# A change to a kernel

A Trainium2 kernel in Tile. Each change is traced through the code before it is run; then its result is given, and at the end why.

## The inputs

From the reference program:

~~~python
D_MODEL = 1024
BATCH = 1
SEQ = 512
DEPTH = 1
GRID_W = 64
CTX_LEN = 256
N_MIX_GROUPS = 4
D_GROUP = D_MODEL // N_MIX_GROUPS
D_MIX = N_MIX_GROUPS * D_GROUP
A_HEADS = 4
A_QK = 32
A_V = D_GROUP // A_HEADS
Q_BLOCK = 128
ROPE_BASE = 10000.0
B_HEADS = 4
B_DIM = D_GROUP // B_HEADS
WIN_R = 8
WIN_C = 16
POOL_SIZES = (2, 4, 8, 16)
POOL_CH = D_GROUP // len(POOL_SIZES)
HY_CH = D_GROUP
HY_ORDER = 2
HY_SHORT = 3
HY_BANDS = 16
HY_EMB = 1 + 2 * HY_BANDS
HY_HIDDEN = 64
HY_SIN_FREQ = 1.0
HY_MIN_DECAY = math.log(1e-2) / 1.5
HY_MAX_DECAY = math.log(1e-2) / 0.3
D_IN = 2 * A_HEADS * 2 * A_QK + A_HEADS * A_V + 3 * B_HEADS * B_DIM + D_GROUP + (HY_ORDER + 1) * HY_CH
N_EXPERTS = 16
N_EXPERT_GROUPS = 4
TOPK_GROUPS = 1
TOP_K = 2
D_EXPERT = 512
EPS = 1e-6
F32 = jnp.float32
DEPTH_2 = 2
N_META = 16
BLOCK = 128
META_PAD = BLOCK - N_META
RMS_EPS = 1e-6
NEG_INF = -1e30
LRU_WIDTH = D_MODEL // 2
LRU_HEADS = 8
LRU_BLOCK_W = LRU_WIDTH // LRU_HEADS
CONV_W = 4
LRU_C = 8.0
def setup_inputs(seed=0):
    out = dict(first_inputs(seed))
    for name, value in second_inputs(seed + 1).items():
        if name != "x":
            out[name + "_2"] = value
    return out
def setup_inputs(seed=0):
    import zlib
    import numpy as np
    out = dict(_drawn_inputs(seed))
    spreads = {}
    factors = {'a_lambda': 8.0,
     'b_rpb': 8.0,
     'mix_norm_ab_2': 3.708,
     'lru_b_a_2': 44.077,
     'lru_b_i_2': 32.54,
     'q_norm_2': 8.0,
     'k_norm_2': 8.0,
     'attn_sinks_2': 200.0,
     'mix_norm_ret_2': 75.863,
     'lru_conv_b_2': 4.927,
     'ffn_norm_2': 8.0}
    for name, (base, spread) in spreads.items():
        noise = np.random.default_rng([zlib.crc32(name.encode()), seed]).standard_normal(out[name].shape)
        drawn = base * np.exp(spread * noise) if base else spread * noise
        out[name] = jnp.asarray(drawn.astype(out[name].dtype))
    for name, factor in factors.items():
        out[name] = (out[name] * factor).astype(out[name].dtype)
    return out
~~~

## The kernel

This version passes the check below. Parts that the changes do not touch are left out, as marked.

~~~python
import itertools
import math
from contextlib import ExitStack
import numpy as np
import concourse.bass as bass
import concourse.tile as tile
from concourse import mybir
P = 128
def f32(a):
    return np.ascontiguousarray(a, dtype=np.float32)
SMALLS = [("ada_b", 48), ("n1g", 8), ("n2g", 8), ("fing", 8), ("pscale", 2), ("hsw", 18), ("hsb", 6),
          ("hskip", 4), ("subln", 1), ("fb1", 1), ("fb2", 1), ("rb", 16), ("alam", 128), ("mnab", 8),
          ("ffng", 16), ("mnret", 8), ("cw", 16), ("cb", 4), ("ba", 4), ("bi", 4), ("lam", 4), ("qn", 1),
          ("kn", 1), ("sinks", 8)]
OFF, _o = {}, 0
for _n, _w in SMALLS:
    OFF[_n] = (_o, _o + _w)
    _o += _w
NSM = _o
NT = 528
SWA_ORDER = [0, 4, 1, 5, 2, 6, 3, 7]
def cols(v, n):
    return np.asarray(v).reshape(n, P).T
def bc(v):
    v = np.asarray(v).reshape(-1)
    return np.broadcast_to(v[None], (P, v.size))
def chunks(w, width):
    w = np.asarray(w)
    k, m = w.shape
    kt = k // P
    return w.reshape(kt, P, m // width, width).transpose(2, 1, 0, 3).reshape(m // width, P, kt * width)
def host_layout(I):
    I = {k: np.asarray(v) for k, v in I.items()}
    d = {}
    sm = {
# ... lines 36 to 40 left out
        "subln": np.tile(I["a_subln_g"][0], 2)[:, None], "fb1": np.tile(I["hy_f_b1"][0], 2)[:, None],
        "fb2": np.tile(I["hy_f_b2"][0], 2)[:, None], "rb": bc(I["router_b"]), "alam": bc(I["a_lambda"][0]),
# ... lines 43 to 47 left out
        "lam": cols(I["lru_lambda_2"][0], 4), "qn": np.tile(I["q_norm_2"][0], 2)[:, None],
        "kn": np.tile(I["k_norm_2"][0], 2)[:, None], "sinks": bc(I["attn_sinks_2"][0]),
# ... lines 50 to 69 left out
    T = np.zeros((2, 64, 4, 16, 64), np.float32)
# ... lines 71 to 106 left out
    for l in range(2):
        W = I["ffn_w_gu_2"][l]
        gg, uu = chunks(W[:, :2816], P), chunks(W[:, 2816:], P)
        gu.append(np.stack([gg, uu], axis=1))
        D = I["ffn_w_down_2"][l].reshape(2, 11, P, 8, P).transpose(0, 3, 2, 1, 4).reshape(16, P, 11 * P)
# ... lines 112 to 115 left out
def rope_tab(npos, rot, theta):
    half = rot // 2
    inv = np.power(np.float32(theta), -np.arange(half, dtype=np.float32) / np.float32(half)).astype(np.float32)
    ang = (np.arange(npos, dtype=np.float32)[:, None] * inv[None]).astype(np.float32).astype(np.float64)
    return np.cos(ang), np.sin(ang)
def consts():
# ... lines 122 to 124 left out
    U = np.triu(np.ones((P, P)), 1)
    PA = np.zeros((P, P))
# ... lines 127 to 134 left out
    maskB = np.tile(np.where(inw, 0.0, -1e30), (2, 1))
# ... lines 136 to 142 left out
    cand_e = np.broadcast_to(np.tile(np.arange(16), 3)[None], (P, 48))
    cand_q = np.broadcast_to(np.repeat(np.arange(1, 4), 16)[None], (P, 48))
    tok = np.arange(P)[:, None] + 128 * np.arange(4)[None]
    PB = np.zeros((P, P))
# ... lines 147 to 180 left out
    co = np.tile(np.concatenate([co, co]), (4, 1))
    si = np.tile(np.concatenate([si, si]), (4, 1))
# ... lines 183 to 187 left out
    L = 512
# ... lines 189 to 198 left out
    C, S = np.cos(fa), -np.sin(fa)
# ... lines 200 to 204 left out
    CN = C[:, :128].copy()
# ... lines 206 to 223 left out
    C2, S2 = np.tile(C2, (2, 1)), np.tile(S2, (2, 1))
# ... lines 225 to 227 left out
    T = np.zeros((4, P, NT))
# ... lines 229 to 243 left out
AF = mybir.ActivationFunctionType
ALU = mybir.AluOpType
X = mybir.AxisListType.X
PSUM = bass.MemoryType.PSUM
DRAM = bass.MemoryType.DRAM
EPS = 1e-6
class Bld:
    def __init__(self, tc, A, coff):
        self.tc, self.nc, self.A, self.coff = tc, tc.nc, A, coff
        self.n = 0
    def nm(self, s):
        self.n += 1
        return f"{s}_{self.n}"
    def t(self, pool, shape, dt=F32, tag=None, bufs=None):
        kw = {}
        if bufs is not None:
            kw["bufs"] = bufs
        return pool.tile(shape, dt, name=self.nm(tag or "t"), tag=tag, **kw)
    def split(self, hi, lo, src, lo_eng=None, hi_eng=None):
        nc = self.nc
        if hi_eng is None:
            nc.scalar.copy(hi, src)
        else:
            hi_eng.tensor_copy(hi, src)
        (lo_eng or nc.vector).tensor_tensor(lo, src, hi.bitcast(F32), op=ALU.subtract)
    def mm3(self, out, terms):
        nc = self.nc
        n = len(terms)
        for i, (lh, ll, rh, rl) in enumerate(terms):
            nc.tensor.matmul(out, lh, rh, start=i == 0, stop=False)
            nc.tensor.matmul(out, lh, rl, start=False, stop=False)
            nc.tensor.matmul(out, ll, rh, start=False, stop=i == n - 1)
    def rsqrt_small(self, pool, ssq, n, inv_n, eps=EPS):
        nc = self.nc
        v = self.t(pool, [P, n], tag="rs_v", bufs=2)
        nc.vector.tensor_scalar(v, ssq, inv_n, eps, op0=ALU.mult, op1=ALU.add)
        r = self.t(pool, [P, n], tag="rs_r", bufs=4)
        nc.gpsimd.tensor_tensor(r, v, self.mhalf[:, :n], op=ALU.pow)
        return r
def load_split(b, ring, src, width=1024, lo_eng=None, raw=None):
    nc = b.nc
    if raw is None:
        raw = b.t(ring, [P, b.ringw], tag="raw")
    hi = b.t(ring, [P, b.ringw], F32R, tag="whi", bufs=b.ringhl)
    lo = b.t(ring, [P, b.ringw], F32R, tag="wlo", bufs=b.ringhl)
    nc.sync.dma_start(raw[:, :width], src)
    b.split(hi[:, :width], lo[:, :width], raw[:, :width], lo_eng=lo_eng)
    return hi, lo
def block1_start(b, pool, ps):
    nc, tc, A = b.nc, b.tc, b.A
    sm, ident = b.smv, b.ident
    V, S_, G, T_ = nc.vector, nc.scalar, nc.gpsimd, nc.tensor
# ... lines 296 to 301 left out
    SC, SH = b.t(pool, [P, 8, 2], tag="SC"), b.t(pool, [P, 8, 2], tag="SH")
# ... lines 303 to 346 left out
def hyena_small(b, pool, ps):
    nc, A = b.nc, b.A
    sm = b.smv
    V, S_, G, T_ = nc.vector, nc.scalar, nc.gpsimd, nc.tensor
# ... lines 351 to 362 left out
    MAGIC = 1.5 * 2.0 ** 23
    PI_LO = 2 * math.pi - 6.28125
    for w, src, dst, bias in ((w1, zT, h1, "fb1"), (w2, h1, h2[0:64], "fb2")):
# ... lines 366 to 374 left out
        S_.activation(dst, xs, AF.Sin)
    sF = [b.t(p_, [P, 4, 512], F32R, tag=t_) for p_, t_ in ((b.mixp, "mixAB"), (b.mixp, "xs"))]
    dF = [b.t(pool, [P, 4, 512], F32R, tag=f"dF{i}") for i in range(2)]
    for t_ in range(4):
        h3 = b.t(pool, [P, 4, 256], tag="h3")
        for o in range(2):
            p_ = fm()
            T_.matmul(p_, h2[:, 128 * t_:128 * t_ + 128], w3[:, 512 * o:512 * o + 512], start=True, stop=True)
            dc = dec[:, t_:t_ + 1, :].broadcast_to([P, 2, 256])
            V.tensor_tensor(h3[:, 2 * o:2 * o + 2], p_.rearrange("p (a n) -> p a n", a=2), dc, op=ALU.mult)
        if t_ == 0:
            sqa = b.t(pool, [P, 4, 256], tag="fsa")
            S_.activation(sqa, h3, AF.Square)
# ... lines 388 to 393 left out
        s3, e3 = s_.rearrange("p (o n) -> p o n", o=2), e_.rearrange("p (o n) -> p o n", o=2)
        if t_ == 0:
            V.scalar_tensor_tensor(s3, hv[:, :, 1], b.c0("m0"), hv[:, :, 0], op0=ALU.mult, op1=ALU.add)
        else:
            G.tensor_tensor(s3, hv[:, :, 1], hv[:, :, 0], op=ALU.add)
        V.tensor_tensor(e3, hv[:, :, 0], hv[:, :, 1], op=ALU.subtract)
        b.split(sF[0][:, t_], sF[1][:, t_], s_)
        b.split(dF[0][:, t_], dF[1][:, t_], e_)
    return sF, dF, sqa
def hyena_spectra(b, pool, ps, sF, dF, sqa):
    nc, A = b.nc, b.A
    V, S_, T_ = nc.vector, nc.scalar, nc.tensor
# ... lines 406 to 409 left out
    R = b.t(pool, [P, 512], tag="fR")
    S_.activation(R, pn, AF.Sqrt, bias=b.eps)
    V.reciprocal(R, R)
    K = b.Kd = b.t(b.dram, [2, 4, P, 768], tag="Kd")
    wf = b.c0("wf")
    def put(p_, f, at):
        o = b.t(pool, [P, 512], tag="fout", bufs=2)
        V.scalar_tensor_tensor(o, p_, wf[:, f:f + 1], R, op0=ALU.mult, op1=ALU.mult)
        for a in at:
            nc.scalar.dma_start(K[:, f, :, 256 * a:256 * a + 256].rearrange("o p n -> p o n"),
                                o.rearrange("p (o n) -> p o n", o=2))
    for m, (src, dst) in enumerate(((sF, (0, 2)), (dF, (1,)))):
        w = []
        for kk in range(2):
            raw = b.t(b.ring, [P, 1024], tag="raw")
            nc.sync.dma_start(raw, A["dft"][2 * m + kk])
            tags = [["h3", "fsq", "fsa", "dec"][2 * kk + i] if m == 0 else "xin" for i in range(2)]
            hl = [b.t(pool, [P, 1024], F32R, tag=t_, bufs=6 if m else 1) for t_ in tags]
            b.split(hl[0], hl[1], raw)
            w.append(hl)
# ... lines 430 to 444 left out
def ada_rest(b):
    nc, A = b.nc, b.A
    mod = b.mod = b.t(b.pers1, [P, 32], tag="mod")
    cb = b.t(b.mixp, [P, 1024], tag="mixP")
    nc.sync.dma_start(cb, A["cc"][0:1, :].broadcast_to([P, 1024]))
    nc.scalar.activation(cb, cb, AF.Silu)
    raw = b.t(b.mixp, [P, 2, 1024], tag="mixAB")
    for k in range(32):
        w = raw[:, k % 2]
        nc.sync.dma_start(w, A["ada"][k])
        nc.vector.scalar_tensor_tensor(w, w, 1.0, cb, op0=ALU.mult, op1=ALU.mult, accum_out=mod[:, k:k + 1])
    nc.vector.tensor_tensor(mod, mod, b.smv("ada_b", 16, 32), op=ALU.add)
def fm(b, w, src, n):
    ps = b.mm()
    hi, lo = w
    b.mm3(ps[:, :n], [(hi[:, 128 * k:128 * k + 128], lo[:, 128 * k:128 * k + 128], src[0][:, k], src[1][:, k])
                      for k in range(8)])
    return ps
def tm(b, g, vh, vl):
    T_ = b.nc.tensor
# ... lines 465 to 483 left out
BSEQ = ("c",0,1,2,"c","c",3)
class Attn:
    def __init__(self, b, pool):
        self.b, self.pool = b, pool
    def softmax_e(self, ps):
        b, nc, pool = self.b, self.b.nc, self.pool
        m = b.t(pool, [P, 1], tag="m", bufs=4)
        nc.vector.tensor_reduce(m, ps[:, :768], axis=X, op=ALU.max, negate=True)
        e = b.t(pool, [P, 768], tag="e", bufs=4)
        s = b.t(pool, [P, 1], tag="s", bufs=6)
        nc.scalar.activation(e, ps[:, :768], AF.Exp, bias=m, accum_out=s)
        return e, s
    def tiles(self):
        b, pool = self.b, self.pool
        return ([b.t(pool, [P, 3, 256], F32R, tag="ath", bufs=3) for _ in range(2)],
                [b.t(pool, [P, 3, 256], F32R, tag="atl", bufs=3) for _ in range(2)])
    def put(self, a, ath, atl, qi):
        b = self.b
        for k2 in range(2):
            ps = b.tp()
            for j in range(3):
                k = 3 * k2 + j
                b.nc.tensor.transpose(ps[:, 128 * j:128 * j + 128], a[:, 128 * k:128 * k + 128], b.ident)
            src = ps[:, :384].rearrange("p (k q) -> p k q", k=3)
            d = slice(128 * qi, 128 * qi + 128)
            b.split(ath[k2][:, :, d], atl[k2][:, :, d], src)
    def av(self, v, pair, ath, atl):
        b = self.b
        ps = b.at()
        b.mm3(ps[:, :256], [(v[0][:, k, 128 * pair:128 * pair + 128], v[1][:, k, 128 * pair:128 * pair + 128],
                             ath[k // 3][:, k % 3, :], atl[k // 3][:, k % 3, :]) for k in range(6)])
        return ps
def block1_mix(b, dbg):
    nc, tc, A = b.nc, b.tc, b.A
    c0, sm, ident, pp = b.c0, b.smv, b.ident, b.pers1
    V, S_, G, T_ = nc.vector, nc.scalar, nc.gpsimd, nc.tensor
    ring = b.ring
    rest, outer = ExitStack(), ExitStack()
    hlp = rest.enter_context(tc.tile_pool(name="hl", bufs=1, side="right", reuse_waits="tile"))
    b.hl = hl = [b.t(hlp, [P, 8, 512], F32R, tag=f"hl{i}") for i in range(2)]
    hcx = ExitStack()
    hcp = hcx.enter_context(tc.tile_pool(name="hc", bufs=1, side="right", reuse_waits="tile"))
    b.hc = hc = [b.t(hcp, [P, 8, 256], F32R, tag=f"hc{i}") for i in range(2)]
    with tc.tile_pool(name="start", bufs=1, reuse_waits="tile") as pool, \
            tc.tile_pool(name="psS", bufs=1, space=PSUM, reuse_waits="tile") as ps:
        block1_start(b, pool, ps)
    psB = outer.enter_context(tc.tile_pool(name="psB", bufs=1, space=PSUM, reuse_waits="tile"))
    b.sc = lambda: b.t(psB, [P, 1024], tag="sc", bufs=2)
    b.at = b.tp = lambda: b.t(psB, [P, 512], tag="tp", bufs=2)
    resB = outer.enter_context(tc.tile_pool(name="resB", bufs=1, reuse_waits="tile"))
    shared = outer.enter_context(tc.tile_pool(name="attn", bufs=1, reuse_waits="tile"))
    at = Attn(b, shared)
    a1x, a2x = ExitStack(), ExitStack()
    a1 = a1x.enter_context(tc.tile_pool(name="attnA", bufs=1, reuse_waits="tile"))
    ropeA = b.t(a1, [P, 2, 512], tag="rope")
    nc.sync.dma_start(ropeA, A["ropeA"].rearrange("p (a n) -> p a n", a=2))
    def rope_q(ps, scale):
        u = b.t(a1, [P, 528], tag="ru")[:, :512]
        S_.activation(u, ps, AF.Copy, scale=scale)
        a = b.t(a1, [P, 528], tag="ra")[:, :512]
        V.scalar_tensor_tensor(a, ps, scale, ropeA[:, 0], op0=ALU.mult, op1=ALU.mult)
        p2 = b.at()
        T_.matmul(p2, c0("PA"), u, start=True, stop=True)
        s = b.t(a1, [P, 528], tag="rsn")[:, :512]
        V.tensor_tensor(s, p2, ropeA[:, 1], op=ALU.mult)
        G.tensor_tensor(a, a, s, op=ALU.add)
        return a
    def q_A(g):
        qr = rope_q(fm(b, load_split(b, ring, A["w_fm"][g], lo_eng=G), hl, 512), 32.0 ** -0.5)
        if g == 0:
            q = [b.t(a1, [P, 512], F32R, tag=f"qA{i}") for i in range(2)]
        else:
            q = [b.t(resB, [P, 2, 512], F32R, tag=f"qB{i}")[:, 0] for i in range(2)]
        b.split(q[0], q[1], qr)
        return q
# ... lines 559 to 584 left out
    a2 = a2x.enter_context(tc.tile_pool(name="attnA2", bufs=1, reuse_waits="tile"))
# ... lines 586 to 599 left out
    for g in range(2):
# ... lines 601 to 641 left out
        ps = b.at()
        T_.matmul(ps, c0("blk"), sq, start=True, stop=True)
        R = b.t(a1, [P, 528], tag="ra")[:, :512]
        S_.activation(R, ps, AF.Sqrt, bias=b.eps)
# ... lines 646 to 649 left out
        ps = fm(b, load_split(b, ring, A["w_fm"][10 + j], lo_eng=G), hl, 512)
        o = xs[:, j]
        w = lambda i: sm("hsw", 6 * i + j)
        S_.activation(o, ps, AF.Identity, bias=sm("hsb", j), scale=w(1))
# ... lines 654 to 657 left out
        ps = fm(b, load_split(b, ring, A["w_fm"][4 + g], lo_eng=G), hl, 512)
# ... lines 659 to 665 left out
    bp = bpx.enter_context(tc.tile_pool(name="attnB", bufs=1, reuse_waits="tile"))
# ... lines 667 to 698 left out
    with tc.tile_pool(name="conv", bufs=1, side="right", reuse_waits="tile") as pool:
# ... lines 700 to 707 left out
def pool_mix(b, pool, mixP):
    nc, A = b.nc, b.A
    S_, G = nc.scalar, nc.gpsimd
# ... lines 711 to 714 left out
        ps = fm(b, load_split(b, b.ring, A["w_fm"][8 + i]), b.hl, 512)
# ... lines 716 to 733 left out
def pool_out(b, pw, mixP):
    for i in range(2):
        ps = b.mm()
        b.nc.tensor.matmul(ps, pw[:, 128 * i:128 * i + 128], mixP[:, i], start=True, stop=True)
        b.nc.scalar.activation(mixP[:, i], ps, AF.Copy, scale=b.smv("pscale", i))
def hyena_conv(b, pool, xs):
    nc, tc, A = b.nc, b.tc, b.A
    sm, ident = b.smv, b.ident
    V, S_, G, T_ = nc.vector, nc.scalar, nc.gpsimd, nc.tensor
    CS = []
    for m in range(2):
        d = b.t(pool, [P, 2, 4, 512], F32R, tag=f"CS{m}")
        for kk in range(2):
            raw = b.t(b.ring, [P, 1024], tag="raw")
            nc.sync.dma_start(raw, A["dft"][2 * m + kk])
            r2 = raw.rearrange("p (a n) -> p a n", a=2)
            b.split(d[:, 0, 2 * kk:2 * kk + 2], d[:, 1, 2 * kk:2 * kk + 2], r2)
        CS.append(d)
    raw = b.t(b.ring, [P, 1024], tag="raw")
    nc.sync.dma_start(raw, A["dft"][4])
    FM = b.t(pool, [P, 2, 1024], F32R, tag="FM")
    b.split(FM[:, 0], FM[:, 1], raw)
    yield
    def longconv(src, order):
        vt = [b.t(pool, [P, 4, 256], F32R, tag=f"vt{i}") for i in range(2)]
        for t_ in range(4):
            ps = b.mm()
            for i in range(2):
                T_.transpose(ps[:, 128 * i:128 * i + 128], src[i][:, 128 * t_:128 * t_ + 128], ident)
            b.split(vt[0][:, t_], vt[1][:, t_], ps[:, :256])
        Y = [b.t(pool, [P, 4, 512], F32R, tag=f"Y{i}") for i in range(2)]
        for f in range(4):
            Kt = b.t(pool, [P, 768], tag="Kt", bufs=2)
            nc.sync.dma_start(Kt, b.Kd[order, f])
            ps = b.mm()
            for m in range(2):
                def lh(i, k):
                    if m == 1 and f == 0:
                        return FM[:, i, 128 * k:128 * k + 128]
                    return CS[m][:, i, k, 128 * f:128 * f + 128]
                b.mm3(ps[:, 256 * m:256 * m + 256], [(lh(0, k), lh(1, k), vt[0][:, k], vt[1][:, k]) for k in range(4)])
            t1, t2 = b.t(pool, [P, 512], tag="ct1", bufs=2), b.t(pool, [P, 512], tag="ct2")
            V.tensor_tensor(t1, ps, Kt[:, 0:512], op=ALU.mult)
            V.tensor_tensor(t2, ps, Kt[:, 256:768], op=ALU.mult)
            G.tensor_tensor(t1[:, :256], t1[:, :256], t1[:, 256:], op=ALU.subtract)
            G.tensor_tensor(t1[:, 256:], t2[:, :256], t2[:, 256:], op=ALU.add)
            b.split(Y[0][:, f], Y[1][:, f], t1)
        out = []
        for i in range(2):
            ps = b.mm()
            terms = []
            for m in range(2):
                for f in range(4):
                    r = [FM[:, j, 512:] if (m == 1 and f == 0) else CS[m][:, j, f] for j in range(2)]
                    w = slice(256 * m + 128 * i, 256 * m + 128 * i + 128)
                    terms.append((Y[0][:, f, w], Y[1][:, f, w], r[0], r[1]))
            b.mm3(ps, terms)
            t1 = b.t(pool, [P, 512], tag="ct1", bufs=2)
            V.scalar_tensor_tensor(t1, src[i], sm("hskip", 2 * order + i), ps, op0=ALU.mult, op1=ALU.add)
            out.append(t1)
        return out
    y = longconv([xs[:, 4], xs[:, 5]], 0)
    for i in range(2):
        G.tensor_tensor(xs[:, i], xs[:, i], y[i], op=ALU.mult)
    yield
    y = longconv([xs[:, 0], xs[:, 1]], 1)
    for i in range(2):
        G.tensor_tensor(xs[:, 2 + i], xs[:, 2 + i], y[i], op=ALU.mult)
RAW2, HL2 = 14, 5
ZAT = 4
SPARE = 6
def gather(b, x, gid):
    b.nc.gpsimd.indirect_dma_start(out=x, out_offset=None, in_=b.hl2d, in_offset=bass.IndirectOffsetOnAxis(ap=gid, axis=0),
                                   bounds_check=511, oob_is_err=False)
    return x
def block1_out(b, x2p, dbg):
    nc, tc, A = b.nc, b.tc, b.A
    c0, sm, ident, pp = b.c0, b.smv, b.ident, b.pers1
    V, S_, G, T_ = nc.vector, nc.scalar, nc.gpsimd, nc.tensor
    b.hl2d = b.t(b.dram, [512, 1024], tag="hl2d")
    b.yd = b.t(b.dram, [1024, 1024], tag="yd")
    b.tab = b.t(b.dram, [8192, 2], I32, tag="tab")
    with ExitStack() as es:
        pool = es.enter_context(tc.tile_pool(name="wo", bufs=1, reuse_waits="tile"))
        ps = es.enter_context(tc.tile_pool(name="psW", bufs=1, space=PSUM, reuse_waits="tile"))
        mm = lambda: b.t(ps, [P, 512], tag="wmm", bufs=2)
        sp = lambda: b.t(ps, [P, 512], tag="wsm", bufs=2)
        tp = lambda: b.t(ps, [P, 512], tag="wtp", bufs=2)
        mx = [None] * 8
        for ks, src, (lp, tag) in (((4, 5), [b.mixP[:, 0], b.mixP[:, 1]], (pool, "ml")), ((6, 7), b.mixH, (b.mixp, "mixP")),
                                   ((0, 1, 2, 3), [b.mixAB[:, k] for k in range(4)], (b.mixp, "xs"))):
            ml = b.t(lp, [P, len(ks), 512], F32R, tag=tag)
            for i, k in enumerate(ks):
                mx[k] = (b.t(pool, [P, 512], F32R, tag=f"mx{k}"), ml[:, i])
                b.split(*mx[k], src[i])
        xl2 = b.xl2 = b.t(x2p, [P, 8, 512], tag="xl2")
        zt = b.t(pool, [P, 64, 2], I32, tag="zt")
        G.memset(zt[:, :, 0], 4096)
        G.memset(zt[:, :, 1], 0)
        nc.gpsimd.dma_start(b.tab.rearrange("(p n) o -> p (n o)", p=P), zt.rearrange("p n o -> p (n o)"))
        ent = b.t(pool, [P, 4, 2, 2], I32, tag="ent")
        nc.gpsimd.dma_start(ent[:, :, :, 0], A["tokid"].rearrange("p (t j) -> p t j", j=2))
        rw = b.t(pool, [P, P], tag="rw")
        nc.gpsimd.dma_start(rw, A["rw"])
        g1, sh2, g2 = b.mod[:, 0:8], b.mod[:, 8:16], b.mod[:, 24:32]
        b.g2 = g2
        A2 = b.t(pool, [P, 8], tag="A2")
        V.scalar_tensor_tensor(A2, b.mod[:, 16:24], 1.0, sm("n2g"), op0=ALU.add, op1=ALU.mult)
        cps = sp()
        shrow = b.t(pool, [P, 1024], tag="shrow")
        for h in range(2):
            p2 = tp()
            for k in range(4 * h, 4 * h + 4):
                sb = b.t(pool, [P, P], tag="shb", bufs=4)
                V.tensor_scalar(sb, b.ones, sh2[:, k:k + 1], None, op0=ALU.mult)
                T_.matmul(cps[:, :16], sb, rw[:, 16 * k:16 * k + 16], start=k == 0, stop=k == 7)
                T_.matmul(p2[:, 128 * (k % 4):128 * (k % 4) + 128], sb, ident, start=True, stop=True)
            S_.copy(shrow[:, 512 * h:512 * h + 512], p2)
        c16 = b.t(pool, [P, 16], tag="c16")
        S_.copy(c16, cps[:, :16])
        io = b.t(pool, [P, P], tag="io")
        V.tensor_tensor_scan(io, b.ones, b.ones, -1.0, op0=ALU.mult, op1=ALU.add)
        val = b.t(pool, [P, 4, 2, 3], tag="val")
        for e in range(2):
            V.tensor_scalar(val[:, :, e, 0], c0("tok"), -4096.0, None, op0=ALU.add)
        z = b.t(pool, [P, 512], tag="z")
        G.memset(z, 0.0)
        u = b.t(pool, [P, 8, 512], tag="uT")
        ssq = b.t(pool, [P, 512], tag="ssq")
        lgp = b.t(ps, [P, 512], tag="lgp")
        for f in range(8):
            w = load_split(b, b.ring, A["w_out"][f])
            p_ = mm()
            b.mm3(p_, [(w[0][:, 128 * k:128 * k + 128], w[1][:, 128 * k:128 * k + 128], mx[k][0], mx[k][1])
                       for k in (4, 5, 6, 7, 0, 1, 2, 3)])
            xr = b.t(pool, [P, 512], tag="xr", bufs=3)
            nc.scalar.dma_start(xr, A["xT"][f])
            V.scalar_tensor_tensor(xl2[:, f], p_, g1[:, f:f + 1], xr, op0=ALU.mult, op1=ALU.add)
            S_.activation(u[:, f], xl2[:, f], AF.Copy, scale=A2[:, f:f + 1])
            T_.matmul(lgp[:16], rw[:, 16 * f:16 * f + 16], u[:, f], start=f == 0, stop=f == 7)
            if f == 0:
# ... lines 875 to 908 left out
        for t in range(4):
            for h in range(2):
                p2 = (tp, mm)[h]()
                hs = slice(512 * h, 512 * h + 512)
                r = hr[:, t, hs] if t < 2 else b.t(pool, [P, 512], tag=f"mx{2 * t + h}")
                for j in range(4):
                    T_.transpose(p2[:, 128 * j:128 * j + 128], u[:, 4 * h + j, 128 * t:128 * t + 128], ident)
                with tc.issue_after(ex.ins):
                    S_.activation(r, p2, AF.Copy, scale=r4[:, t:t + 1])
                G.tensor_tensor(r, r, shrow[:, hs], op=ALU.add)
                nc.sync.dma_start(b.hl2d[128 * t:128 * t + 128, hs], r)
        red(s, e, ALU.add)
        V.reciprocal(s, s)
# ... lines 922 to 975 left out
        for e in range(2):
# ... lines 977 to 979 left out
            for t in range(4):
                D = b.t(pool, [P, P], tag="shb", bufs=4)
# ... lines 982 to 1016 left out
def block1_moe(b, dbg):
    nc, tc, A = b.nc, b.tc, b.A
    c0, sm, ident, pp = b.c0, b.smv, b.ident, b.pers1
    V, S_, G, T_ = nc.vector, nc.scalar, nc.gpsimd, nc.tensor
    def expert(pool, ps, xe, gid, ent, weights, keep=None, halves=False):
# ... lines 1022 to 1030 left out
        for i in range(8):
# ... lines 1032 to 1039 left out
            if i in (0, 1, 4):
                yield
        hs = b.t(pool, [P, 512], tag="hs", bufs=2)
        S_.activation(hs, hh[0], AF.Silu)
        V.tensor_tensor(hs, hs, hh[1], op=ALU.mult)
        yield
        p2 = b.t(ps, [P, 512], tag="tp", bufs=2)
        for j in range(4):
            T_.transpose(p2[:, 128 * j:128 * j + 128], hs[:, 128 * j:128 * j + 128], ident)
        th, tl = b.t(pool, [P, 4, P], F32R, tag="th", bufs=2), b.t(pool, [P, 4, P], F32R, tag="tlo", bufs=2)
        b.split(th, tl, p2.rearrange("p (a n) -> p a n", a=4))
        yield
        acc = [b.t(ps, [P, 512], tag="y", bufs=2) for _ in range(2)]
        def product(k, w, h):
            for x_, w_ in ((th, w[0]), (th, w[1]), (tl, w[0])):
                for h_ in h:
                    T_.matmul(acc[h_], x_[:, k], w_[:, 512 * h_:512 * h_ + 512], start=k == 0 and x_ is th and w_ is w[0],
                              stop=k == 3 and x_ is tl)
# ... lines 1058 to 1066 left out
        if keep is None:
            y = b.t(pool, [P, 1024], tag="yo", bufs=2)
            for h in range(2):
                S_.activation(y[:, 512 * h:512 * h + 512], acc[h], AF.Copy, scale=g)
# ... lines 1071 to 1073 left out
            return
        yh, yl, oh = keep()
        gf = b.t(b.x2p, [P, 1], tag="gf", bufs=2)
        G.tensor_copy(gf, gid)
        G.tensor_scalar(oh, b.tok1, gf, None, op0=ALU.is_equal)
        for h in range(2):
            hs_ = slice(512 * h, 512 * h + 512)
            S_.activation(yh[:, hs_], acc[h], AF.Copy, scale=g)
            V.scalar_tensor_tensor(yl[:, hs_], acc[h], g, yh[:, hs_].bitcast(F32), op0=ALU.mult, op1=ALU.subtract)
        yield
    def run(jobs, between=None):
        now = None
        for job in itertools.chain(jobs, [None]):
            nxt = job and job()
            if nxt is None and between:
                between()
            for n in (now, nxt, now, nxt, now, nxt, now):
                if n:
                    next(n)
            now = nxt
    def collect(ys, y1, ps):
        for t in range(4):
            for j, y in enumerate((ys[t], y1[t % 2])):
                nc.sync.dma_start(y, b.yd[512 * j + 128 * t:512 * j + 128 * t + 128])
            (V if t % 2 else G).tensor_tensor(ys[t], ys[t], y1[t % 2], op=ALU.add)
        for f in range(8):
            p2 = b.t(ps, [P, 512], tag="tp", bufs=2)
            for t in range(4):
                T_.transpose(p2[:, 128 * t:128 * t + 128], ys[t][:, 128 * f:128 * f + 128], ident)
            V.scalar_tensor_tensor(b.xl2[:, f], p2, b.g2[:, f:f + 1], b.xl2[:, f], op0=ALU.mult, op1=ALU.add)
    def fetch_ids(gid, code):
        f = b.t(b.pers1, [P, 16], I32, tag="gidf", bufs=2)[:, :gid.shape[1]]
        G.tensor_scalar(f, code, 512.0, -512.0, op0=ALU.is_ge, op1=ALU.mult)
        G.tensor_tensor(gid, f, code, op=ALU.add)
    def extra(pool, ps, xe, j, raw, keep=None):
        sj = b.t(pool, [P, 48], tag="x_s", bufs=2)
        V.scalar_tensor_tensor(sj, b.pos, float(j + 1), b.fl, op0=ALU.is_equal, op1=ALU.mult)
        eq = b.t(pool, [P, 2], tag="x_eq", bufs=2)
        jk = b.t(pool, [P, 48], tag="x_j", bufs=2)
        V.scalar_tensor_tensor(jk, sj, 1.0, c0("cand_e"), op0=ALU.mult, op1=ALU.mult, accum_out=eq[:, 0:1])
        V.scalar_tensor_tensor(jk, sj, 1.0, c0("cand_q"), op0=ALU.mult, op1=ALU.mult, accum_out=eq[:, 1:2])
        a = b.t(pool, [P, 1], tag="x_a", bufs=2)
        V.scalar_tensor_tensor(a, c0("pcol"), 16.0, eq[:, 0:1], op0=ALU.mult, op1=ALU.add)
        ri = b.t(pool, [P, 1], I32, tag="x_ri", bufs=2)
        V.scalar_tensor_tensor(ri, eq[:, 1:2], 2048.0, a, op0=ALU.mult, op1=ALU.add)
        wb = b.t(pool, [P, 1], tag="x_wb", bufs=2)
        V.scalar_tensor_tensor(wb, eq[:, 0:1], 1536.0, c0("pcol"), op0=ALU.mult, op1=ALU.add)
        wi = b.t(pool, [P, 12], I32, tag="x_wi", bufs=2)
        V.tensor_scalar(wi, c0("io16")[:, :12], 128.0, wb, op0=ALU.mult, op1=ALU.add)
        ent = b.t(pool, [P, 2], I32, tag="x_ids", bufs=2)
        G.indirect_dma_start(out=ent, out_offset=None, in_=b.tab, in_offset=bass.IndirectOffsetOnAxis(ap=ri, axis=0))
        gid = b.t(pool, [P, 1], I32, tag="x_gid", bufs=2)
        fetch_ids(gid, ent[:, 0:1])
        def weights(c):
            w = raw()
            hi = b.t(ring, [P, b.ringw], F32R, tag="whi", bufs=b.ringhl)
            lo = b.t(ring, [P, b.ringw], F32R, tag="wlo", bufs=b.ringhl)
            G.indirect_dma_start(out=w, out_offset=None, in_=A["moe"],
                                 in_offset=bass.IndirectOffsetOnAxis(ap=wi[:, c:c + 1], axis=0))
            b.split(hi, lo, w)
            return hi, lo
        return expert(pool, ps, gather(b, xe, gid), gid, ent, weights, keep)
    ring = b.ring2
    with ExitStack() as ph:
        pool = ph.enter_context(tc.tile_pool(name="moe", bufs=1, reuse_waits="tile"))
        ps = ph.enter_context(tc.tile_pool(name="psM", bufs=2, space=PSUM, reuse_waits="tile"))
        b.tok1 = b.t(pool, [P, 512], tag="tok1")
        V.tensor_tensor_scan(b.tok1, b.ones[:, 0:1].broadcast_to([P, 512]), b.ones[:, 0:1].broadcast_to([P, 512]), -1.0,
                             op0=ALU.mult, op1=ALU.add)
        ents = b.t(pool, [P, 16, 2], I32, tag="ents")
        nc.gpsimd.dma_start(ents, b.tab[0:2048].rearrange("(p e) o -> p e o", e=16))
        gids = b.t(pool, [P, 16], I32, tag="gids")
        fetch_ids(gids, ents[:, :, 0])
        xs = b.t(b.mixp, [P, 3, 1024], tag="xs")
        mixP = b.t(b.mixp, [P, 1024], tag="mixP")
        spare = lambda: b.t(pool, [P, 1024], tag="sp", bufs=SPARE)
        fromring = lambda: b.t(ring, [P, b.ringw], tag="raw")
        slots = itertools.cycle([fromring] * RAW2 + [lambda: mixP, lambda: xs[:, 0], lambda: xs[:, 1], lambda: xs[:, 2]]
                                + [spare] * SPARE)
        raw = lambda: next(slots)()
        moe = A["moe"].rearrange("(e c p) n -> e c p n", c=12, p=P)
        job = lambda e: (gids[:, e:e + 1], ents[:, e])
        def plain(e, i):
            gid, ent = (b.gid01[e], b.ent01[e]) if e < 2 else job(e)
            xe = b.hr[:, i % 2]
            if e > 1:
                gather(b, xe, gid)
            return expert(pool, ps, xe, gid, ent, lambda c: load_split(b, ring, moe[e, c], lo_eng=G if e and c % 3 == 2 else None,
                                                                       raw=raw()))
        with tc.manual_schedule(engines={mybir.EngineType.PE}):
            run([lambda e=e: plain(e, e) for e in range(8)] + [lambda: extra(pool, ps, b.hr[:, 0], 0, raw)]
                + [lambda e=e: plain(e, e + 1) for e in range(8, 14)])
        early = {}
        for i, place_ in enumerate([spare] * SPARE + [fromring] * RAW2 + [lambda: mixP]):
            early[i] = place_()
            nc.sync.dma_start(early[i], moe[14 + i // 12, i % 12])
        for e in (14, 15):
            gather(b, b.hr[:, e % 2], job(e)[0])
        n = nc.values_load(b.nex[0:1, 0:1], min_val=0, max_val=7)
        with tc.If(n > 1):
            two = itertools.cycle([xs[:, 0], xs[:, 1]])
            for j in range(1, 7):
                kept = [b.t(pool, [P, 1024], F32R, tag="yo", bufs=2) for _ in range(2)] + [b.t(pool, [P, 512], F32R, tag="hs", bufs=2)]
                for _ in extra(pool, ps, xs[:, 2], j, lambda: next(two), lambda: kept):
                    pass
                for f in range(8):
                    place(b, b.t(ps, [P, 512], tag="gu", bufs=4), f, [kept])
        def last(e):
            def weights(c):
                i = 12 * (e - 14) + c
                if i in early:
                    hi, lo = [b.t(ring, [P, b.ringw], F32R, tag=t_, bufs=b.ringhl) for t_ in ("whi", "wlo")]
                    b.split(hi, lo, early[i], lo_eng=G if c % 3 == 2 else None)
                    return hi, lo
                return load_split(b, ring, moe[e, c])
            return expert(pool, ps, b.hr[:, e % 2], *job(e), weights, lambda: keep(e), e == 15)
        def keep(e):
            if e == 14:
                y = b.t(b.mixp, [P, 3, 1024], F32R, tag="xs")
                ohs.extend([y[:, 2, :512], y[:, 2, 512:]])
            else:
                y = b.t(b.mixp, [P, 2, 1024], F32R, tag="mixAB")
            kept.append((y[:, 0], y[:, 1], ohs[e - 14]))
            return kept[-1]
        kept, ohs = [], []
        with tc.manual_schedule(engines={mybir.EngineType.PE}):
            run([lambda e=e: last(e) for e in (14, 15)],
                lambda: collect([spare() for _ in range(4)], [spare() for _ in range(2)], ps))
            for f in range(8):
                place(b, b.t(ps, [P, 512], tag="tp", bufs=2), f, kept)
def place(b, ps, f, kept):
    fs = slice(128 * f, 128 * f + 128)
    ys = [(y, oh) for yh, yl, oh in kept for y in (yh, yl)]
    for i, (y, oh) in enumerate(ys):
        b.nc.tensor.matmul(ps, y[:, fs], oh, start=i == 0, stop=i == len(ys) - 1)
    b.nc.vector.scalar_tensor_tensor(b.xl2[:, f], ps, b.g2[:, f:f + 1], b.xl2[:, f], op0=ALU.mult, op1=ALU.add)
def block1(b, es, dbg):
    tc = b.tc
    b.dram = es.enter_context(tc.tile_pool(name="dram", bufs=1, space=DRAM))
    right = ExitStack()
    b.pers1 = right.enter_context(tc.tile_pool(name="pers1", bufs=1, side="right", reuse_waits="tile"))
    with ExitStack() as ph:
        b.mixp = ph.enter_context(tc.tile_pool(name="mixp", bufs=1, reuse_waits="tile"))
        b.ringw, b.ringhl = 1024, 2
        with tc.tile_pool(name="psA", bufs=1, space=PSUM) as psA, tc.tile_pool(name="ring1", bufs=3) as b.ring:
            b.mm = lambda: b.t(psA, [P, 512], tag="mm", bufs=2)
            block1_mix(b, dbg)
        x2p = b.x2p = right.enter_context(tc.tile_pool(name="xl2p", bufs=1, side="right", reuse_waits="tile"))
        with tc.tile_pool(name="ring2", bufs=RAW2, side="right", reuse_waits="tile") as b.ring2:
            b.ring, b.ringhl = b.ring2, HL2
            block1_out(b, x2p, dbg)
            block1_moe(b, dbg)
            ph.close()
    b.x2c = right
HV = ((0, 264), (264, 528))
class Blk2:
    def __init__(self, b, ring, xp, ps):
        self.b, self.nc, self.tc, self.ring, self.xp, self.ps = b, b.nc, b.tc, ring, xp, ps
        self.acc = self.cyc(*range(8))
    def tmp(self, i):
        return self.b.t(self.xp, [P, NT], tag=f"xt{i}", bufs=2 - i)
    def bank(self, i):
        return self.b.t(self.ps, [P, 512], tag=f"p{i}")
    def cyc(self, *banks):
        it = itertools.cycle(banks)
        return lambda: self.bank(next(it))
    def norm(self, gain, cuts):
        b, nc = self.b, self.nc
        pool = self.xp
        o0, o1 = cuts[0][0], cuts[-1][1]
        n = o1 - o0
        h = b.hT
        out = [b.t(pool, [P, 8, n], F32R, tag=f"x{i}") for i in range(2)]
        R = b.t(pool, [P, n], tag="xR")
        a = self.tmp(1)[:, :n]
        for f in range(8):
            g, hf = gain[:, f:f + 1], h[:, f, o0:o1]
            nc.scalar.activation(out[0][:, f], hf, AF.Copy, scale=g)
            nc.vector.scalar_tensor_tensor(out[1][:, f], hf, g, out[0][:, f].bitcast(F32), op0=ALU.mult, op1=ALU.subtract)
            if f == 0:
                nc.scalar.activation(a, hf, AF.Square)
            else:
                s = self.tmp(0)[:, :n]
                nc.scalar.activation(s, hf, AF.Square)
                nc.gpsimd.tensor_tensor(a, a, s, op=ALU.add)
        for c0, c1 in cuts:
            ps = self.acc()
            nc.tensor.matmul(ps[:, :c1 - c0], b.ones, a[:, c0 - o0:c1 - o0], start=True, stop=True)
            nc.scalar.activation(R[:, c0 - o0:c1 - o0], ps[:, :c1 - c0], AF.Sqrt, bias=b.eps, scale=1 / 1024)
        nc.vector.reciprocal(R, R)
        return out, R
    def first(self, x3, step):
        b, nc = self.b, self.nc
        V, S_, G, T_ = nc.vector, nc.scalar, nc.gpsimd, nc.tensor
        h, fing, mnab = b.hT, b.smv("fing"), b.smv("mnab")
        bank = self.cyc(4, 5)
        out = [b.t(self.xp, [P, 8, NT], F32R, tag=f"x{i}") for i in range(2)]
        self.x = out
        R = b.t(self.xp, [P, NT], tag="xR")
        with self.tc.tile_pool(name="first", bufs=1, reuse_waits="tile") as pool:
# ... lines 1274 to 1329 left out
    def lin_step(self, k, ws, x, accs, nk=8):
        ks = slice(128 * k, 128 * k + 128)
        for w, acc in zip(ws, accs):
            for wi, xi in ((0, 0), (0, 1), (1, 0)):
                for a, (c0, c1) in zip(acc, HV):
                    self.nc.tensor.matmul(a[:, :c1 - c0], w[wi][:, ks], x[xi][:, k, c0:c1],
                                          start=k == 0 and wi == 0 and xi == 0, stop=k == nk - 1 and wi == 1)
    def lin(self, w, x, cuts, nk=8, o=0, acc=None):
        nc = self.nc
        acc = [(acc or self.acc)() for _ in cuts]
        for k in range(nk):
            ks = slice(128 * k, 128 * k + 128)
            for wi, xi in ((0, 0), (0, 1), (1, 0)):
                for a, (c0, c1) in zip(acc, cuts):
                    nc.tensor.matmul(a[:, :c1 - c0], w[wi][:, ks], x[xi][:, k, c0 - o:c1 - o],
                                     start=k == 0 and wi == 0 and xi == 0, stop=k == nk - 1 and wi == 1)
        return acc
    def lin2(self, w, x, cuts, o):
        nc = self.nc
        acc = [self.acc() for _ in cuts]
        for k in range(11):
            ww, kk = (w[0], k) if k < 6 else (w[1], k - 6)
            ks = slice(128 * kk, 128 * kk + 128)
            for wi, xi in ((0, 0), (0, 1), (1, 0)):
                for a, (c0, c1) in zip(acc, cuts):
                    nc.tensor.matmul(a[:, :c1 - c0], ww[wi][:, ks], x[xi][:, k, c0 - o:c1 - o],
                                     start=k == 0 and wi == 0 and xi == 0, stop=k == 10 and wi == 1)
        return acc
def swiglu(B, layer, cuts):
    b, nc, tc = B.b, B.nc, B.tc
    A = b.A
    o = cuts[0][0]
    n = cuts[-1][1] - o
    with ExitStack() as es:
        pool = es.enter_context(tc.tile_pool(name=f"ffn{layer}", bufs=1, reuse_waits="tile"))
# ... lines 1365 to 1407 left out
def lru(B, pool, x, R, mixh, mixl, lin, gate):
    b, nc, A = B.b, B.nc, B.b.A
    sm = b.smv
    V, S_, G, T_ = nc.vector, nc.scalar, nc.gpsimd, nc.tensor
# ... lines 1412 to 1462 left out
def swa_in(B, pool, x, R, pre, lin, pn, sw, step):
    b, nc, A = B.b, B.nc, B.b.A
    c0, sm, ident = b.c0, b.smv, b.ident
    V, S_, G, T_ = nc.vector, nc.scalar, nc.gpsimd, nc.tensor
# ... lines 1467 to 1475 left out
        ps = pre[t] if t < len(pre) else B.lin(load_split(b, B.ring, A["ab_in"][7 + t]), x, HV, acc=lin)
# ... lines 1477 to 1494 left out
    ps = sw()
# ... lines 1496 to 1498 left out
    ps = sw()
# ... lines 1500 to 1525 left out
def swa(B, pool, qkv, mixh, mixl, sw, st, so):
    b, nc = B.b, B.nc
    c0, sm, ident = b.c0, b.smv, b.ident
    V, S_, G, T_ = nc.vector, nc.scalar, nc.gpsimd, nc.tensor
# ... lines 1530 to 1572 left out
    for j in range(4):
        q2 = [b.t(pool, [P, NT], F32R, tag=f"qt{i}") for i in range(2)]
        b.split(q2[0], q2[1], u[1 + j])
        for g in range(2):
            o, hd = 64 * g, j + 4 * g
            pt = b.t(pool, [P, 1024], tag="pt", bufs=2)
            pmt = b.t(pool, [16, 512], tag="pmt", bufs=2)
            m4, s4, e4 = [b.t(pool, [P, 4], tag=t_, bufs=2) for t_ in ("wm_", "ws_", "we_")]
            pes = []
            for n in range(4):
# ... lines 1583 to 1618 left out
LRU_AT = (1, 3, 5, 7)
def mixer_ab(B, dbg):
    b, nc, tc = B.b, B.nc, B.tc
    A = b.A
# ... lines 1623 to 1628 left out
    with ExitStack() as es:
        pool = es.enter_context(tc.tile_pool(name="ab", bufs=1, reuse_waits="tile"))
# ... lines 1631 to 1633 left out
        def step():
            if next(n) in LRU_AT:
                next(lg)
# ... lines 1637 to 1645 left out
LV = ((16, 528),)
def mixer_ret(B, dbg):
    b, nc, tc = B.b, B.nc, B.tc
    A = b.A
    sm, ident = b.smv, b.ident
    V, S_, G, T_ = nc.vector, nc.scalar, nc.gpsimd, nc.tensor
    with ExitStack() as es:
        pool = es.enter_context(tc.tile_pool(name="ret", bufs=1, reuse_waits="tile"))
# ... lines 1654 to 1662 left out
        ps = B.acc()
# ... lines 1664 to 1671 left out
        for hh in range(2):
            yh, yl = [b.t(pool, [P, 8, 512], F32R, tag=f"ry{i}") for i in range(2)]
            for h2 in range(2):
                h = 2 * hh + h2
# ... lines 1676 to 1679 left out
                def rot(j0, cuts, scale, dst, off):
                    p1 = B.lin(load_split(b, B.ring, A["ret_qk"][j0]), x, cuts)
                    p2 = B.lin(load_split(b, B.ring, A["ret_qk"][j0 + 1]), x, cuts)
                    for a1, a2, (c0, c1) in zip(p1, p2, cuts):
                        w = c1 - c0
                        for i, (u, v, op) in enumerate(((a1, a2, ALU.subtract), (a2, a1, ALU.add))):
                            s1, s2 = B.tmp(0), B.tmp(1)
                            V.scalar_tensor_tensor(s1[:, :w], u[:, :w], scale, rp[:, 0, c0:c1], op0=ALU.mult, op1=ALU.mult)
                            V.scalar_tensor_tensor(s2[:, :w], v[:, :w], scale, rp[:, 1, c0:c1], op0=ALU.mult, op1=ALU.mult)
                            G.tensor_tensor(s1[:, :w], s1[:, :w], s2[:, :w], op=op)
                            b.split(dst[0][:, i, c0 + off:c1 + off], dst[1][:, i, c0 + off:c1 + off], s1[:, :w])
# ... lines 1691 to 1751 left out
                R = b.t(pool, [P, 512], tag="rR")
                S_.activation(R, ps, AF.Sqrt, bias=b.eps, scale=1 / 512)
                V.reciprocal(R, R)
                for vt in range(4):
# ... lines 1756 to 1760 left out
                    V.tensor_tensor(s1, s1, os_[vt], op=ALU.mult)
                    b.split(yh[:, 4 * h2 + vt], yl[:, 4 * h2 + vt], s1)
            for f in range(8):
                w = load_split(b, B.ring, A["ret_out"][8 * hh + f])
                a = B.lin(w, (yh, yl), LV, o=16)[0]
                V.tensor_tensor(b.hT[:, f, 16:], b.hT[:, f, 16:], a, op=ALU.add)
FV = ((16, 528),)
def block2(b, out, dbg):
    nc, tc = b.nc, b.tc
    with tc.tile_pool(name="hres", bufs=1, reuse_waits="tile") as hp, \
            tc.tile_pool(name="x", bufs=1, reuse_waits="tile") as xp, \
            tc.tile_pool(name="ring3", bufs=3, reuse_waits="tile") as ring, \
            tc.tile_pool(name="ps2", bufs=1, space=PSUM, reuse_waits="tile") as ps:
        b.ring, b.ringw, b.ringhl = ring, 1024, 3
        b.hT = b.t(hp, [P, 8, NT], tag="hT")
        B = Blk2(b, ring, xp, ps)
        def dump(n):
            if dbg is not None and n in dbg:
                nc.sync.dma_start(dbg[n].rearrange("(f p) n -> p f n", p=P), b.hT)
# ... lines 1780 to 1788 left out
def build(tc, A, coff, out, dbg=None):
    nc = tc.nc
    b = Bld(tc, A, coff)
    with ExitStack() as es:
        pp = b.persist = es.enter_context(tc.tile_pool(name="persist", bufs=1))
# ... lines 1794 to 1807 left out
def kernel(**inputs):
# ... lines 1809 to 1813 left out
    A = {n: nc.dram_tensor(f"in_{n}", a.shape, mybir.dt.from_np(a.dtype), kind="ExternalInput").ap()
         for n, a in arrays.items()}
    out = nc.dram_tensor("out_0_dram", (1024, 512), F32, kind="ExternalOutput").ap()
# ... lines 1817 to 1821 left out
~~~

## The check

Each version is built for the chip and then run in the instruction-level simulator with its race detector on. The run must end, and the outputs must be finite and agree with the reference within bounds. A version can fail by a data race, a semaphore race, a deadlock, NaN or inf, wrong values, a read of memory that it has not written, or a refusal by the build. The simulator fills memory that was never written with NaN and refuses most reads of bytes that still belong to an earlier tile. Tile gives a tile its slot at its first write; tiles of one tag take their slots in the order in which the code first writes them, while other ready work may be reordered; a deadlock over slots is found when the kernel is built.

## Change 1, to the kernel above

~~~diff
--- before.py
+++ after.py
@@ -801,7 +801,7 @@
         G.tensor_tensor(xs[:, 2 + i], xs[:, 2 + i], y[i], op=ALU.mult)
 RAW2, HL2 = 14, 5
 ZAT = 4
-SPARE = 6
+SPARE = 4
 def gather(b, x, gid):
     b.nc.gpsimd.indirect_dma_start(out=x, out_offset=None, in_=b.hl2d, in_offset=bass.IndirectOffsetOnAxis(ap=gid, axis=0),
                                    bounds_check=511, oob_is_err=False)
@@ -1173,7 +1173,7 @@
         with tc.If(n > 1):
             two = itertools.cycle([xs[:, 0], xs[:, 1]])
             for j in range(1, 7):
-                kept = [b.t(pool, [P, 1024], F32R, tag="yo", bufs=2) for _ in range(2)] + [b.t(pool, [P, 512], F32R, tag="hs", bufs=2)]
+                kept = [b.t(pool, [P, 1024], F32R, tag=t_) for t_ in ("yh", "yl")] + [b.t(pool, [P, 512], F32R, tag="hs", bufs=2)]
                 for _ in extra(pool, ps, xs[:, 2], j, lambda: next(two), lambda: kept):
                     pass
                 for f in range(8):
~~~

### Trace

1. The diff, in order.
 - Hunk 1: `SPARE = 6` becomes `4`. This sets `bufs=SPARE` of tag `sp` in pool `moe` ([P,1024] fp32, 4096 bytes per partition per slot), the number of `spare` entries in `slots`, and the number in the `early` list.
 - Hunk 2: inside `tc.If(n > 1)` the two F32R [P,1024] tiles of `kept` move from tag `yo` (bufs=2) to new tags `yh` and `yl`, each with the pool's default `bufs=1`. Tag `hs` stays.

2. Space. `sp` gives back 2 × 4096 = 8192 bytes per partition. `yh` and `yl` add 2 × 4096 = 8192. Tag `yo` remains because the plain experts use it with bufs=2. The net is zero, so no growth in pool `moe`.

3. New tags, trips of the If body. Is `yh` written before it is read? In `expert`, `yh, yl, oh = keep()` is followed by `S_.activation(yh[:, hs_], acc[h], ...)` and `V.scalar_tensor_tensor(yl[:, hs_], ...)` for h = 0, 1, which covers columns 0:1024. `place` then reads `y[:, fs]` for f = 0..7. At j = 1 the slots are free. At j = 2 the new `yh` waits for the j = 1 `place` matmuls, which need nothing from j = 2. At j = 6 it is the same. Under `yo` the two tiles also filled both slots per trip, so the occupancy is equal. Operands are unchanged: F32R in SBUF, written by ScalarE and VectorE, read by TensorE. This closes on `kept` being consumed within its own trip.

4. The `slots` cycle. It now has 14 + 4 + 4 = 22 places, against 24. Each `spare()` call makes a fresh tile of tag `sp`. Is an older one still needed when it comes round? In the printed users the staged weights are consumed by `b.split(hi, lo, ...)` in `load_split` or `weights`, so each slot is released after its split. `mixP` and `xs` parts are reused as the same tile with tracked dependencies. Fewer places only bring reuse earlier.

5. The `early` list. Its length is 4 + 14 + 1 = 19, so i runs 0..18: `spare` 0..3, ring 4..17, `mixP` 18. `last(e)` asks i = 12·(e−14)+c, with i = 0..23. For i < 19 it splits `early[i]`, and for 19..23 it goes to `load_split(b, ring, moe[e, c])`, which makes its own `raw`. The address `moe[14 + i // 12, i % 12]` matches. The ring has RAW2 = 14 slots, and chunk 19 takes the slot of the first early ring tile, i = 4, which expert 14 splits first. No wait circle arises.

6. The remaining user of `sp`: `collect([spare() for _ in range(4)], [spare() for _ in range(2)], ps)`. It is called by `between()` in `run` when `nxt is None`. With jobs 14 and 15, that is the third trip, after all seven steps of 14. Early tiles 0..3 belong to chunks 0..3 of expert 14, so they are split and free by then. All four `sp` slots are available.

7. First writes inside `collect`. Each `for t` trip writes `ys[t]` and then `y1[t % 2]` by `nc.sync.dma_start(y, b.yd[...])`:
 - t = 0: `ys[0]` takes slot 1, `y1[0]` slot 2.
 - t = 1: `ys[1]` takes slot 3, `y1[1]` slot 4.
 - t = 2: `ys[2]` needs a fifth slot.

8. Can one of the four be released first? `ys[0]` and `ys[1]` are read by `T_.transpose(..., ys[t][:, 128 * f:...], ident)` for every f = 0..7, and each p2 bank is completed with t = 2 and t = 3. `y1[0]` is the same tile object at t = 2, where it is written again and read in `tensor_tensor(ys[2], ys[2], y1[0])`, an instruction that needs `ys[2]`. `y1[1]` is held likewise by t = 3, needing `ys[3]`. Every release depends on an instruction behind the write of `ys[2]`.

9. Could another write order escape? At the last add, four `ys` tiles must be live for the transposes, plus one `y1` operand: five tiles against four slots. No order fits, and tag order is fixed anyway. With six slots, all six tiles fitted.

10. `collect` stands outside the `tc.If` and is always traced. The omitted parts of `expert` and `head` cannot shorten these lifetimes, since `ys` and `y1` are private to `collect`.

11. Weighing. Hunk 2 is neutral. The slot circle on tag `sp` is certain on every schedule and is met while the kernel is built, before any simulated value exists. Space does not grow, so a refusal for space is not expected. The forecast is a deadlock over slots found at build time.

Verdict before the run: it deadlocks (chance of passing: 2 in 100).

### Result

The version deadlocked.

~~~text
DeadlockException: Deadlock detected!
Tile sp_2090_9132 (needed by I-9142, InstDMACopy from kernel.py::1097) is waiting for a slot of tag 'sp' of pool 'moe' (bufs=4); all of that tag's slots are held by sp_2088_9130, sp_2089_9131, sp_2092_9134, sp_2093_9135.
Tile whi_2113_9247 (needed by I-9250, InstTensorCopy from kernel.py::265) is waiting for a slot of tag 'whi' of pool 'ring2' (bufs=5); all of that tag's slots are held by whi_2102_9196, whi_2104_9206, whi_2106_9216, whi_2108_9226, whi_2110_9236.
If the tiles on a line above must be live at the same time, raise bufs= for their tag or give some of them another tag.
  line 1817, in kernel: with tile.TileContext(nc) as tc:
~~~

## Trying a fix

Steps 7 to 9 found it: the message's tile sp_2090 is ys[2], and the four holders are ys[0], ys[1] and both y1 tiles. The whi line is likely its consequence. The repair moves the y1 pair to the idle slots of yh and yl.

~~~diff
--- before.py
+++ after.py
@@ -1199,5 +1199,5 @@
         with tc.manual_schedule(engines={mybir.EngineType.PE}):
             run([lambda e=e: last(e) for e in (14, 15)],
-                lambda: collect([spare() for _ in range(4)], [spare() for _ in range(2)], ps))
+                lambda: collect([spare() for _ in range(4)], [b.t(pool, [P, 1024], tag=t_) for t_ in ("yh", "yl")], ps))
             for f in range(8):
                 place(b, b.t(ps, [P, 512], tag="tp", bufs=2), f, kept)
~~~

The four ys tiles now fill exactly the four sp slots, and each y1 tile has a slot whose last use is the place call of the If. Tags yh and yl keep 4096 bytes each, so the space total stays. The risks are a slot freed inside the If and reused outside, which tag hs already does, and a further circle in expert 15 hidden by the first. Both look small. Chance of passing: 90 in 100.

The patched version passed the check.

The run confirms that the build completes and that the values agree with `yh` and `yl` used again after the `If`; the patched version was not run on a chip. The patch cures the fault for the check, and both hunks of the change stay. The `y1` loads now wait for the last `place` of the `If` on those slots, but they were traced behind that `If` already. The `early` list also holds several `sp` tiles together, but it takes exactly `SPARE` of them, so its count falls with the constant and fits the four slots.

## Why change 1 failed

The deciding rule is that a tile waits for its slot from its first write until a holder is released, and a holder is released only after its last use. When every holder's last use depends on the waiting write, directly or through work held behind it, no order of the remaining work helps. The failing build showed this rule at work.

Before the change, tag `sp` had six slots for the six tiles of `collect`, so no first write there waited for another tile of `collect`.

On a chip. The build stops while the instructions are being ordered, so no program exists and nothing reaches a chip.

The trace in hindsight. Steps 6 to 9 decided it and hold: `sp` has four slots, six tiles are requested, and the fifth first write is that of `ys[2]`. Step 10 names a `head` that appears nowhere in the printed code; the verdict does not depend on it.

The trace did not foresee the second wait, on `whi`. It is likely a consequence of the first: expert 15's last steps are traced after `collect`, and `manual_schedule` keeps the TensorE order, so their matmuls stand behind the blocked transposes. That line is gone in the patched version, although the patch leaves `whi` alone.

Step 4's remark about release after the split rests partly on the left-out lines of `expert`, but the verdict does not depend on it.

To carry over. When a constant that sets `bufs` of a shared tag is lowered, visit every user of that tag, count the tiles that must be live together in each, and follow their first writes in code order against the new slot count.
